# A change to a kernel

A Trainium2 kernel in raw Bass. Each change is traced through the code before it is run; then its result is given, and at the end why.

## The inputs

From the reference program:

~~~python
D_MODEL = 1024
BATCH = 1
SEQ = 256
DEPTH = 2
D_MIX = D_MODEL
ML_WIDTH = D_MIX // 2
ML_HEADS = 4
ML_HEAD_DIM = ML_WIDTH // ML_HEADS
RG_WIDTH = D_MIX - ML_WIDTH
RG_BLOCKS = 8
RG_BLOCK_DIM = RG_WIDTH // RG_BLOCKS
RG_C = 8.0
CONV_WIDTH = 4
CHUNK = 128
D_IN = 4 * ML_WIDTH + 2 * ML_HEADS + 2 * RG_WIDTH
D_FF_DENSE = ((8 * D_MODEL // 3 + 127) // 128) * 128
N_EXPERTS = 8
TOP_K = 2
D_FF_EXPERT = 7 * D_MODEL // 2
N_DENSE = (DEPTH + 1) // 2
N_MOE = DEPTH // 2
EPS = 1e-6
kernel_name = 'hybrid_mlstm_rglru_moe'
_drawn_inputs = setup_inputs
def setup_inputs(seed: int = 0) -> dict:
    key = jax.random.key(seed)
    ks = jax.random.split(key, 32)
    def nrm(k, shape, scale):
        return scale * jax.random.normal(k, shape, jnp.float32)
    def gain(k, shape):
        return 1.0 + 0.02 * jax.random.normal(k, shape, jnp.float32)
    f_bias = jnp.linspace(3.0, 6.0, ML_HEADS, dtype=jnp.float32)
    ml_b_if = jnp.concatenate([nrm(ks[3], (DEPTH, ML_HEADS), 0.1),
                               f_bias + nrm(ks[4], (DEPTH, ML_HEADS), 0.1)], axis=-1)
    u = jax.random.uniform(ks[10], (DEPTH, RG_WIDTH), jnp.float32, 0.9, 0.999)
    a0 = u ** (1.0 / RG_C)
    rg_lam = jnp.log(a0) - jnp.log1p(-a0)
    return {
        'x': nrm(ks[0], (BATCH, SEQ, D_MODEL), 1.0),
        'norm_mix_g': gain(ks[1], (DEPTH, D_MODEL)),
        'w_in': nrm(ks[2], (DEPTH, D_MODEL, D_IN), D_MODEL ** -0.5),
        'ml_b_if': ml_b_if,
        'ml_norm_g': gain(ks[5], (DEPTH, ML_WIDTH)),
        'rg_conv_w': nrm(ks[6], (DEPTH, CONV_WIDTH, RG_WIDTH), CONV_WIDTH ** -0.5),
        'rg_conv_b': nrm(ks[7], (DEPTH, RG_WIDTH), 0.01),
        'rg_w_a': nrm(ks[8], (DEPTH, RG_BLOCKS, RG_BLOCK_DIM, RG_BLOCK_DIM), RG_BLOCK_DIM ** -0.5),
        'rg_b_a': nrm(ks[9], (DEPTH, RG_WIDTH), 0.01),
        'rg_w_x': nrm(ks[11], (DEPTH, RG_BLOCKS, RG_BLOCK_DIM, RG_BLOCK_DIM), RG_BLOCK_DIM ** -0.5),
        'rg_b_x': nrm(ks[12], (DEPTH, RG_WIDTH), 0.01),
        'rg_lam': rg_lam,
        'rg_norm_g': gain(ks[13], (DEPTH, RG_WIDTH)),
        'w_out': nrm(ks[14], (DEPTH, D_MIX, D_MODEL), D_MIX ** -0.5),
        'norm_ffn_g': gain(ks[15], (DEPTH, D_MODEL)),
        'ffn_w_gate': nrm(ks[16], (N_DENSE, D_MODEL, D_FF_DENSE), D_MODEL ** -0.5),
        'ffn_w_up': nrm(ks[17], (N_DENSE, D_MODEL, D_FF_DENSE), D_MODEL ** -0.5),
        'ffn_w_down': nrm(ks[18], (N_DENSE, D_FF_DENSE, D_MODEL), D_FF_DENSE ** -0.5),
        'moe_w_router': nrm(ks[19], (N_MOE, D_MODEL, N_EXPERTS), D_MODEL ** -0.5),
        'moe_w_gate': nrm(ks[20], (N_MOE, N_EXPERTS, D_MODEL, D_FF_EXPERT), D_MODEL ** -0.5),
        'moe_w_up': nrm(ks[21], (N_MOE, N_EXPERTS, D_MODEL, D_FF_EXPERT), D_MODEL ** -0.5),
        'moe_w_down': nrm(ks[22], (N_MOE, N_EXPERTS, D_FF_EXPERT, D_MODEL), D_FF_EXPERT ** -0.5),
        'norm_final_g': gain(ks[23], (D_MODEL,)),
    }
def setup_inputs(seed=0):
    import zlib
    import numpy as np
    out = dict(_drawn_inputs(seed))
    spreads = {}
    factors = {'ml_norm_g': 2.922, 'rg_b_a': 21.59, 'rg_b_x': 10.694, 'norm_final_g': 8.479}
    for name, (base, spread) in spreads.items():
        noise = np.random.default_rng([zlib.crc32(name.encode()), seed]).standard_normal(out[name].shape)
        drawn = base * np.exp(spread * noise) if base else spread * noise
        out[name] = jnp.asarray(drawn.astype(out[name].dtype))
    for name, factor in factors.items():
        out[name] = (out[name] * factor).astype(out[name].dtype)
    return out
~~~

## The kernel

This version passes the check below. Parts that the changes do not touch are left out, as marked.

~~~python
from contextlib import ExitStack
import numpy as np
import concourse.bass as bass
from concourse import mybir
F32 = mybir.dt.float32
F32R = mybir.dt.float32r
I32 = mybir.dt.int32
U32 = mybir.dt.uint32
ALU = mybir.AluOpType
ACT = mybir.ActivationFunctionType
AX = mybir.AxisListType
P = 128
BANK = 512
RAW = 6
SPLIT = 3
UNIT = 2048
# ... lines 17 to 26 left out
def hybrid_kernel(nc, x, norm_mix_g, w_in, ml_b_if, ml_norm_g, rg_conv_w, rg_conv_b, rg_w_a, rg_b_a,
                  rg_w_x, rg_b_x, rg_lam, rg_norm_g, w_out, norm_ffn_g, ffn_w_gate, ffn_w_up,
                  ffn_w_down, moe_w_router, moe_w_gate, moe_w_up, moe_w_down, norm_final_g, out):
    _, S, D = x.shape
    LAYERS = w_in.shape[0]
    ML = ml_norm_g.shape[1]
    RG = rg_lam.shape[1]
# ... lines 34 to 39 left out
    TT = S // P
    KD = D // P
    KR = RG // P
    GB = rg_w_a.shape[2]
    CONV_PAD = TAPS - 1
    assert (LAYERS, TT, KD, KR, H, DH, E) == (2, 2, 8, 4, 4, P, 8)
    COLS = UNIT // KD
    MIX_UNITS = (4 * ML + 2 * RG) // COLS
    OUT_UNITS = D * D // (P * UNIT)
    FFN_STEPS = FD // COLS
    MIX0 = 0
    FFN0 = MIX0 + MIX_UNITS + OUT_UNITS
    MIX1 = FFN0 + 3 * FFN_STEPS
    MOE0 = MIX1 + MIX_UNITS + OUT_UNITS
    FB = FE // BANK
    ITEM_UNITS = 6 * FB
    OVER = E
    assert MIX_UNITS == 12 and OUT_UNITS == 4 and FFN_STEPS % 2 == 1 and ITEM_UNITS % RAW == 0
    with ExitStack() as ctx:
        def sb(name, shape, dt=F32):
            return ctx.enter_context(nc.sbuf_tensor(name, shape, dt))
# ... lines 61 to 76 stand in the diff
        small_lo = sb("small_lo", [P, SMALL + P], F32R)
        small_raw = sb("small_raw", [P, SMALL + P])
        smallT = sb("smallT", [E, S])
        ident = sb("ident", [P, P])
        tri = sb("tri", [P, P])
        ones = sb("ones", [P, P])
        last = sb("last", [P, P])
        acausal = sb("acausal", [P, P])
        iota = sb("iota", [P, P])
        block_a = sb("block_a", [P, KR, P])
        block_x = sb("block_x", [P, KR, P])
        gain_row = sb("gain_row", [P, D])
        if_bias = sb("if_bias", [P, LAYERS, 2 * H])
        arena = [sb(f"arena{i}", [P, 1024]) for i in range(10)]
        x_pad = sb("x_pad", [P, KR, S + CONV_PAD])
        PROWS = LAYERS * (2 * KD + (TAPS + 5) * KR)
        pcol = sb("pcol", [P, PROWS])
        sml = sb("sml", [P, 512])
        qT, kT, v_tok, sig_o, w_dec, decT, num_s, kwc, r_g, i_g = arena
        c4 = lambda t: t[:, :].rearrange("p (c h s) -> p c h s", c=TT, h=H)
        hv = lambda t: t.rearrange("p (h s) -> p h s", h=H)
        rv = lambda t: t[:, :].rearrange("p (k s) -> p k s", k=KR)
        hv4 = lambda bank: bank.rearrange("p (h s) -> p h s", h=H)
        num_s_half = lambda c: num_s[:, c * BANK:(c + 1) * BANK]
        kw_tok = kwc[:, 0:BANK].rearrange("p (h s) -> p h s", h=H)
        c_st = kwc[:, BANK:2 * BANK].rearrange("p (h s) -> p h s", h=H)
        xc = xn[:, 0, :].rearrange("p (k s) -> p k s", k=KR)
        gate_g = xn[:, 1, :].rearrange("p (k s) -> p k s", k=KR)
        silu_s = qT[:, :].rearrange("p (b n) -> p b n", b=2)
        hid = kT[:, :].rearrange("p (b n) -> p b n", b=2)
# ... lines 107 to 113 left out
        ssq, std, rstd = cols(TT), cols(TT), cols(TT)
# ... lines 115 to 125 left out
        lam_n, lam_e, lam_a, lam_b, lam_c, decay = (cols(KR) for _ in range(6))
        nb_a, nb_x = cols(KR), cols(KR)
# ... lines 128 to 139 left out
        topi = sb("topi", [P, TT, E], U32)
        tab = sb("tab", [1, 32], I32)
        ovm = sb("ovm", [1, E, E])
        TAB_N, TAB_E = 25, 17
        FIRST, at = {}, 0
        PARAMS = (("mix", norm_mix_g, KD), ("ffn", norm_ffn_g, KD), ("conv", rg_conv_w, TAPS * KR), ("conv_b", rg_conv_b, KR),
                  ("b_a", rg_b_a, KR), ("b_x", rg_b_x, KR), ("lam", rg_lam, KR), ("rgn", rg_norm_g, KR))
# ... lines 147 to 155 left out
        ps = ctx.enter_context(nc.psum_tensor("ps", [P, 8, BANK], F32))
        SM = 2
        loaded = [sem(f"unit_loaded{i}") for i in range(RAW)]
        hi_done, lo_done = sem("unit_hi_done"), sem("unit_lo_done")
        used = sem("unit_used")
# ... lines 161 to 166 left out
        resid_ready, std_ready, xn_ready = sem("resid_ready"), sem("std_ready"), sem("xn_ready")
        xT_ps, u_hi_s, u_lo_s = sem("xT_in_psum"), sem("u_hi_s"), sem("u_lo_s")
        proj_out = sem("projection_evacuated")
        small_ps, smallT_s = sem("small_ps"), sem("smallT_s")
        acc_half = sem("acc_first_tile")
# ... lines 172 to 182 left out
        a_s, a2_s, sqrt_in, sqrt_out = sem("decay_s"), sem("decay_sq_s"), sem("sqrt_in"), sem("sqrt_out")
        ix_s, y_s = sem("gated_input_s"), sem("y_rg_raw_s")
# ... lines 185 to 198 left out
        def mix_cols(l, j):
            starts = [4 * ML + 2 * H, 0, ML, 2 * ML, 4 * ML + 2 * H + RG, 3 * ML]
            if j < MIX_UNITS:
                c = starts[j // 2] + COLS * (j % 2)
# ... lines 203 to 208 stand in the diff
                for w, t in ((rg_w_a, block_a), (rg_w_x, block_x)):
                    eng.dma_start(t[GB * h:GB * h + GB, :, GB * h:GB * h + GB],
# ... lines 211 to 213 left out
        def _(sp):
            def load(n, src, k, extra=0):
                if n >= RAW:
                    sp.wait_ge(lo_done, extra + (n - RAW + 1))
                sp.dma_start(unit3(raw[n % RAW], k), src).then_inc(loaded[n % RAW], 16)
            def mixer(l, base, first=0):
                for j in range(first, MIX_UNITS + OUT_UNITS):
                    load(base + j, mix_cols(l, j), KD if j < MIX_UNITS else 2)
            sp.dma_start(resid[:, :, :], x_v).then_inc(x_loaded, 16)
            mixer(0, MIX0)
            gate_v, up_v, down_v = deep(ffn_w_gate[0]), deep(ffn_w_up[0]), deep(ffn_w_down[0])
            load(FFN0, gate_v[:, :, 0:COLS], KD)
            load(FFN0 + 1, up_v[:, :, 0:COLS], KD)
            with sp.Fori(0, FFN_STEPS // 2) as it:
                for a in range(2):
                    n, i = FFN0 + 2 + 3 * a, it * 2 + (1 + a)
                    load(n, gate_v[:, :, bass.ds(i * COLS, COLS)], KD, it * 6)
                    load(n + 1, up_v[:, :, bass.ds(i * COLS, COLS)], KD, it * 6)
                    load(n + 2, down_v[:, bass.ds(it * 4 + 2 * a, 2), :], 2, it * 6)
            load(MIX1 - 1, down_v[:, 2 * FFN_STEPS - 2:2 * FFN_STEPS, :], 2)
            sp.wait_ge(gx_ps, 1)
            load_blocks(sp, 1)
            mixer(1, MIX1)
            sp.wait_ge(yml_s, LAYERS)
            sp.dma_start(gain_row[:, :], norm_final_g.partition_broadcast(P)).then_inc(final_loaded, 16)
            half = KD // 2
            def expert_units(e, extra):
# ... lines 241 to 243 left out
                def gate_up(n, i, extra):
                    for m, v in enumerate((g_v, u_v)):
                        for a in range(2):
                            load(n + 2 * m + a, v[:, bass.ds(e, 1), half * a:half * a + half, bass.ds(i * BANK, BANK)]
# ... lines 248 to 265 left out
            for a in range(2):
                load(MOE0 + a, deep(moe_w_gate[0, 0])[:, 0:half, 0:BANK], half, (n_over + E) * ITEM_UNITS)
            sp.wait_ge(fin_s, 2)
            for t in range(TT):
                sp.dma_start(out_v[:, t, :], xn[:, t, :]).then_inc(out_s, 16)
            sp.wait_ge(out_s, 16 * TT)
        @block.gpsimd
        def _(pool):
# ... lines 274 to 292 left out
            for l in range(LAYERS):
                pool.wait_ge(conv_s, l + 1)
                pool.wait_ge(gx_read, l + 1)
                g.tensor_tensor(rv(i_g), rv(i_g), xc, ALU.mult).then_inc(ix_s, 1)
                pool.wait_ge(a_s, l + 1)
                g.tensor_tensor(kT[:, :], r_g[:, :], r_g[:, :], ALU.mult).then_inc(a2_s, 1)
                pool.wait_ge(y_s, l + 1)
                g.tensor_tensor(r_g[:, :], i_g[:, :], i_g[:, :], ALU.mult).then_inc(ysq_s, 1)
        @block.scalar
        def _(act):
# ... lines 303 to 311 stand in the diff
                        if t == 0:
                            act.wait_ge(x_loaded, 16)
                            act.wait_ge(consts_s, 1)
                    else:
                        act.wait_ge(resid_ready, 2 * m - 1 + t)
                    std_tile(t)
            def std_tile(t):
                act_own.after(act, a.activation(xn[:, t, :], resid[:, t, :], ACT.Square, accum_out=ssq[:, t:t + 1]))
                a.activation(std[:, t:t + 1], ssq[:, t:t + 1], ACT.Sqrt, bias=eps_c, scale=1.0 / D).then_inc(std_ready, 1)
            def norm_hi(m, l, which):
                act.wait_ge(pcol_s, 1)
                for b in range(4):
                    act.wait_ge(xT_ps, 4 * m + b + 1)
                    for k in (2 * b, 2 * b + 1):
                        ins = a.activation(u_hi[:, k, :], ps[:, 4 + b, (k % 2) * S:(k % 2) * S + S], ACT.Copy,
                                           scale=pc(l, which, k))
                    ins.then_inc(u_hi_s, 1)
            def mixer(l, base):
                if l == 0:
                    norm_std(0)
                    hi(base)
                    act.wait_ge(small_loaded, 16 * (3 + 2 * LAYERS))
                    act.wait_ge(small_zero, 1)
# ... lines 335 to 346 stand in the diff
                    tiles = bank.rearrange("p (k s) -> p k s", k=2)
                    by_tok = lambda t: t[:, :].rearrange("p (c n) -> p c n", c=TT)[:, :, second * COLS:(second + 1) * COLS]
                    if part == 0:
                        ins = a.copy(x_pad[:, 2 * second:2 * second + 2, CONV_PAD:], tiles)
                    elif part in (1, 2):
                        ins = a.copy((qT, kT)[part - 1][:, second * BANK:(second + 1) * BANK], bank)
                    elif part == 3:
                        ins = a.copy(by_tok(v_tok), tiles)
# ... lines 355 to 359 left out
                def recurrent_gate(out_t, bias):
                    for k in range(KR):
# ... lines 362 to 394 stand in the diff
                for c in range(TT):
                    act.wait_ge(dt_ps, 2 * l + c + 1)
                    ins = a.copy(decT[:, c * BANK:(c + 1) * BANK], ps[:, 4 + c, :])
                ins.then_inc(decT_s, 1)
                act.wait_ge(c_ps, l + 1)
                a.copy(c_st, ps[:, 3, :].rearrange("p (h s) -> p h s", h=H))
# ... lines 401 to 421 stand in the diff
            at = 0
            for _, src, n in PARAMS:
# ... lines 424 to 426 left out
            sm = lambda i: small_raw[:, i * KD * E:(i + 1) * KD * E].rearrange("p (k n) -> p k n", k=KD)
# ... lines 428 to 435 left out
            mixer(0, MIX0)
            hi(FFN0)
            hi(FFN0 + 1)
            norm_std(1)
            norm_hi(1, 0, "ffn")
            def ffn_step(n, par, i, extra, turns, has_down):
                if has_down:
                    hi(n + 2, extra, turns)
                act.wait_ge(used, extra + n + 1)
# ... lines 445 to 448 left out
                hi(nxt, extra, turns)
                act.wait_ge(hid_s, i + 1)
                if has_down:
                    act.wait_ge(used, extra + n)
                a.copy(hid_hi[:, par, :], hid[:, par, :]).then_inc(hT_hi, 1)
                hi(nxt + 1, extra, turns)
            ffn_step(FFN0, 0, 0, 0, 0, False)
            with act.Fori(0, FFN_STEPS // 2) as it:
                for b in range(2):
                    ffn_step(FFN0 + 2 + 3 * b, (1 + b) % 2, it * 2 + (1 + b), it * 6, it, True)
            mixer(1, MIX1)
            hi(MOE0)
            hi(MOE0 + 1)
            norm_std(3)
            norm_hi(3, 1, "ffn")
            act.wait_ge(gdiff_s, 1)
            a.activation(gexp, gdiff, ACT.Exp).then_inc(gexp_s, 1)
            def gather_hi(count):
                for b in range(2):
                    act.wait_ge(gat_ps, count * 2 + (b + 1))
                    for k in range(4 * b, 4 * b + 4):
                        ins = a.activation(u_hi[:, k, 0:P], ps[:, 5 + b, (k % 4) * P:(k % 4) * P + P], ACT.Copy,
                                           scale=pc(1, "ffn", k))
# ... lines 472 to 475 left out
            with act.Fori(0, n_over + E) as j:
                ju, jt = j * ITEM_UNITS, j * (ITEM_UNITS // RAW)
                def silu(n, k, extra=0):
                    act.wait_ge(used, ju + extra + (n + 1))
                    act.wait_ge(mhid, j * FB + k)
                    a.activation(silu_s[:, 0, :], ps[:, 0, :], ACT.Silu).then_inc(msilu, 1)
                def hT(k):
                    act.wait_ge(mhT_ps, j * FB + k + 1)
                    a.copy(hid_hi[:, 0, :], ps[:, 2, :]).then_inc(mhT_hi, 1)
                h = lambda n, extra=0, turns=0: hi(MOE0 + n, ju + extra, jt + turns)
# ... lines 486 to 497 left out
                a.copy(slotT[:, :, :], ps[:, 7, 0:TT * P].rearrange("p (t s) -> p t s", t=TT)).then_inc(sT_s, 1)
# ... lines 499 to 514 left out
                for b in range(2):
                    act.wait_ge(used, ju + (MOE0 + ITEM_UNITS))
                    a.copy(y_hi[:, b * BANK:(b + 1) * BANK], ps[:, 3 + b, :]).then_inc(yh_s, 1)
# ... lines 518 to 521 left out
        def _(dve):
            v = nc.vector
            own = lambda ins: dve_own.after(dve, ins)
# ... lines 525 to 537 stand in the diff
                        ins = v.scalar_tensor_tensor(u_lo[:, k, :], ps[:, 4 + b, (k % 2) * S:(k % 2) * S + S],
                                                     pc(l, which, k), u_hi[:, k, :].bitcast(F32), ALU.mult, ALU.subtract)
                    ins.then_inc(u_lo_s, 1)
            def log1p(z, s_, s2, p):
                own(v.tensor_scalar(s_, z, 2.0, None, ALU.add))
                own(v.reciprocal(s_, s_))
# ... lines 544 to 546 left out
                for n in (13, 11, 9, 7, 5, 3):
                    own(v.scalar_tensor_tensor(p, p, 1.0 / n, s2, ALU.add, ALU.mult))
                own(v.scalar_tensor_tensor(p, p, 1.0, s_, ALU.add, ALU.mult))
# ... lines 550 to 555 stand in the diff
                    ins = v.tensor_tensor(r, ps[:, bank + 2 * t + h, :], r, ALU.add)
                ins.then_inc(resid_ready, 1)
# ... lines 558 to 574 stand in the diff
                                    bc(if_bias[:, l, :], 1, [P, TT, 2 * H]), ALU.add))
                ig, fg = z_if[:, :, 0:H], z_if[:, :, H:2 * H]
                c2 = lambda t: t.rearrange("p (c h) -> p c h", c=TT)
                v.scalar_tensor_tensor(c2(nabs), fg, -1.0, fg, ALU.mult, ALU.min).then_inc(nabs_s, 1)
                v.scalar_tensor_tensor(lam_n, pcs(l, "lam"), -1.0, pcs(l, "lam"), ALU.mult, ALU.min).then_inc(lamn_s, 1)
                dve.wait_ge(ef_s, l + 1)
# ... lines 581 to 594 stand in the diff
                v.tensor_tensor(decT[:, :].rearrange("p (n s) -> p n s", s=P), bc(ident[:, :], 1, [P, TT * H, P]),
                                bc(r_in, 2, [P, TT * H, P]), ALU.mult).then_inc(diag_s, 1)
                dve.wait_ge(proj_out, l * MIX_UNITS + 2)
                for j in range(TAPS):
                    for k in range(KR):
                        row = x_pad[:, k, j:j + S]
                        tap = pc(l, "conv", j * KR + k)
                        if j == 0:
                            ins = v.tensor_scalar(xc[:, k, :], row, tap, pc(l, "conv_b", k), ALU.mult, ALU.add)
                        else:
                            ins = v.scalar_tensor_tensor(xc[:, k, :], row, tap, xc[:, k, :], ALU.mult, ALU.add)
# ... lines 606 to 612 stand in the diff
                own(ins)
                own(v.tensor_reduce(cmax, w_dec[:, :].rearrange("p (n s) -> p n s", s=P), AX.X, ALU.max))
# ... lines 615 to 621 stand in the diff
                own(v.tensor_tensor(m_run[:, H:2 * H], cmax[:, H:2 * H], m_prev, ALU.max))
                v.tensor_tensor(exp_in[:, 0:H], r_in[:, 0:H], sel_out[:, 0:H], ALU.subtract)
                v.tensor_tensor(exp_in[:, H:2 * H], m_prev, m_run[:, H:2 * H], ALU.subtract)
                v.scalar_tensor_tensor(exp_in[:, 2 * H:4 * H], b_cum, -1.0, m_run, ALU.mult,
# ... lines 626 to 632 stand in the diff
                    w = w_dec[:, c * BANK:(c + 1) * BANK]
                    ins = v.scalar_tensor_tensor(w, ps[:, 6 + c, :], float(DH) ** -0.5, w, ALU.mult, ALU.mult)
                ins.then_inc(dec_s, 1)
                dve.wait_ge(kt_ps, l + 1)
# ... lines 637 to 649 stand in the diff
                own(v.tensor_tensor(hv(num_s_half(1)), hv4(ps[:, 4, :]), bc(isc, 2, [P, H, P]), ALU.mult))
                v.tensor_tensor(num_s_half(1), ps[:, 7, :], num_s_half(1), ALU.add)
                own(v.tensor_tensor(den[:, H:2 * H], den[:, H:2 * H], qn, ALU.add))
                own(v.scalar_tensor_tensor(den, den, -1.0, den, ALU.mult, ALU.max))
                own(v.tensor_tensor(den, den, exp_out[:, 2 * H:4 * H], ALU.max))
                own(v.reciprocal(den, den))
                v.tensor_tensor(hv(num_s_half(0)), hv4(ps[:, 6, :]), bc(den[:, 0:H], 2, [P, H, P]), ALU.mult)
# ... lines 657 to 688 stand in the diff
                                    u_hi[:, 2 * b:2 * b + 2, :].bitcast(F32), ALU.subtract).then_inc(yT_lo, 1)
                lo(base + 16)
                dve.wait_ge(used, base + 14)
                for t in range(TT):
                    for h in range(2):
                        r = resid[:, t, h * BANK:(h + 1) * BANK]
# ... lines 695 to 710 stand in the diff
                dve.wait_ge(used, extra + (n + 2))
                dve.wait_ge(silu_done, i + 1)
                v.tensor_tensor(hid[:, par, :], silu_s[:, par, :], ps[:, 2 + par, :], ALU.mult).then_inc(hid_s, 1)
                nxt = n + (3 if has_down else 2)
                lo(nxt, extra)
                dve.wait_ge(hT_hi, i + 1)
                v.tensor_tensor(hid_lo[:, par, :], hid[:, par, :], hid_hi[:, par, :].bitcast(F32),
                                ALU.subtract).then_inc(hT_lo, 1)
                lo(nxt + 1, extra)
            ffn_step(FFN0, 0, 0, 0, False)
# ... lines 721 to 733 stand in the diff
            def slots(q):
                for t in range(TT):
# ... lines 736 to 752 left out
            v.tensor_tensor(chosen, hot1, hot2, ALU.add).then_inc(chosen_s, 1)
# ... lines 754 to 756 left out
            own(v.tensor_scalar(slot_of[:, :, 0:E], topf, -1.0, None, ALU.add))
            slots(slice(0, 1))
            v.tensor_scalar(slot_of[:, :, E:2 * E], topf, -1.0 - P, None, ALU.add)
            v.memset(tabf, 0.0)
            own(v.tensor_scalar(ov, ps[:, SM, 32:32 + E], float(P), None, ALU.is_gt))
            own(v.tensor_tensor_scan(ovc, ov, zero8, 0.0, ALU.add, ALU.add))
# ... lines 763 to 766 left out
            own(v.tensor_reduce(tabf[0:1, TAB_E:TAB_E + E], ovm[:, :, :], AX.X, ALU.add))
            v.tensor_copy(tabf[0:1, 1:1 + E], iota[0:1, 0:E])
            v.tensor_scalar(tabf[0:1, 1 + E:1 + 2 * E], tabf[0:1, TAB_E:TAB_E + E], float(OVER), None, ALU.add)
# ... lines 770 to 773 left out
            own(v.tensor_scalar(gw1, gexp, 1.0, None, ALU.add))
            own(v.reciprocal(gw1, gw1))
# ... lines 776 to 780 left out
            for q in range(2):
                ins = v.tensor_tensor(gate2[:, :, q * E:(q + 1) * E], hot1, hot2, ALU.add)
            own(ins)
            n_over = dve.value_load(tab[0:1, TAB_N:TAB_N + 1], min_val=0, max_val=E)
            def gather_lo(count):
                for b in range(2):
                    dve.wait_ge(g_hi, count * 2 + (b + 1))
                    for k in range(4 * b, 4 * b + 4):
                        ins = v.scalar_tensor_tensor(u_lo[:, k, 0:P], ps[:, 5 + b, (k % 4) * P:(k % 4) * P + P],
                                                     pc(1, "ffn", k), u_hi[:, k, 0:P].bitcast(F32), ALU.mult, ALU.subtract)
                    ins.then_inc(g_lo, 1)
            SCATTER = (5, 6, 7, 2)
            def scatter_add(j, q):
                for n, b in enumerate(SCATTER):
                    t, h = n // 2, n % 2
                    r = resid[:, t, h * BANK:(h + 1) * BANK]
                    dve.wait_ge(sc_ps, j * 4 + (n + 1))
                    v.scalar_tensor_tensor(r, ps[:, b, :], gate2[:, t, q], r, ALU.mult, ALU.add).then_inc(sc_add, 1)
            gather_lo(0)
            with dve.Fori(0, n_over + E) as j:
# ... lines 801 to 803 left out
                def mult(n, k, extra=0):
                    dve.wait_ge(used, ju + extra + (n + 1))
                    dve.wait_ge(msilu, j * FB + (k + 1))
                    v.tensor_tensor(hid[:, 0, :], silu_s[:, 0, :], ps[:, 1, :], ALU.mult).then_inc(mhid, 1)
                def hT(k):
                    dve.wait_ge(mhT_hi, j * FB + (k + 1))
                    v.tensor_tensor(hid_lo[:, 0, :], ps[:, 2, :], hid_hi[:, 0, :].bitcast(F32), ALU.subtract).then_inc(mhT_lo, 1)
                l_ = lambda n, extra=0: lo(MOE0 + n, ju + extra)
# ... lines 812 to 841 left out
                for b in range(2):
                    dve.wait_ge(yh_s, j * 2 + (b + 1))
                    v.tensor_tensor(y_lo[:, b * BANK:(b + 1) * BANK], ps[:, 3 + b, :],
                                    y_hi[:, b * BANK:(b + 1) * BANK].bitcast(F32), ALU.subtract).then_inc(yl_s, 1)
# ... lines 846 to 848 left out
            for t in range(TT):
                dve.wait_ge(std_ready, 9 + t)
                own(v.reciprocal(rstd[:, t:t + 1], std[:, t:t + 1]))
                v.scalar_tensor_tensor(xn[:, t, :], resid[:, t, :], rstd[:, t:t + 1], gain_row[:, :],
                                       ALU.mult, ALU.mult).then_inc(fin_s, 1)
        @block.tensor
        def _(pe):
# ... lines 856 to 861 left out
                    ins = T.matmul(out_ap, lhsT, rhs, start=first and n == 0, stop=final and n == PASSES - 1)
                return ins
# ... lines 864 to 870 stand in the diff
            def norm_T(m):
# ... lines 872 to 883 stand in the diff
                ins.then_inc(small_ps, 1)
            def small_back(i, signal):
                pe.wait_ge(smallT_s, i)
# ... lines 887 to 897 stand in the diff
            def by_token(n, bank):
                ready(n)
                w = split(n, KD)
                for t in range(TT):
                    for k in range(KD):
                        ins = triple(ps[:, bank, t * COLS:(t + 1) * COLS], lambda a: u_[a][:, k, t * P:(t + 1) * P],
                                     lambda a: w(a)[:, k, :], k == 0, k == KD - 1)
                ins.then_inc(used, 1)
            def rows_product(n, x_of, bank, first, final, tiles=TT, half=False):
                w = split(n, 2)
                for t in range(tiles):
                    for r in range(2):
                        for h in range(2):
                            ins = triple(ps[:, bank + 2 * t + h, :], lambda a: x_of(a, r, t),
                                         lambda a: w(a)[:, r, h * BANK:(h + 1) * BANK],
                                         first and r == 0, final and r == 1)
                    if half and t == 0:
                        ins.then_inc(acc_half, 1)
# ... lines 916 to 925 stand in the diff
                    (by_token if j // 2 in (3, 5) else by_column)(base + j, j % 2)
                unit(0)
# ... lines 928 to 934 left out
                for c in range(TT):
                    ins = T.matmul(ps[:, 4 + c, :], ones[:, :], decT[:, c * BANK:(c + 1) * BANK], start=True, stop=True)
# ... lines 937 to 941 left out
                pe.wait_ge(proj_out, l * MIX_UNITS + 6)
                head = lambda t, h, c: t[:, h * S + c * P:h * S + (c + 1) * P]
                col = lambda b, h: ps[:, b, h * P:(h + 1) * P]
                for c in range(TT):
                    for h in range(H):
                        ins = T.matmul(col(6 + c, h), head(qT, h, c), head(kT, h, c), start=True, stop=True)
                ins.then_inc(qk_ps, 1)
                for h in range(H):
                    ins = T.transpose(col(3, h), head(kT, h, 0), ident[:, :])
# ... lines 951 to 955 left out
                for k in range(KR):
# ... lines 957 to 960 left out
                for k in range(KR):
# ... lines 962 to 971 left out
                pe.wait_ge(proj_out, l * MIX_UNITS + 8)
# ... lines 973 to 994 left out
                for t in range(TT):
                    for k in range(KR):
                        ins = T.matmul(ps[:, SM, 48 + t:49 + t], rv(r_g)[:, k, t * P:(t + 1) * P], ones[:, 0:1],
                                       start=k == 0, stop=k == KR - 1)
# ... lines 999 to 1001 left out
                pe.wait_ge(proj_out, (l + 1) * MIX_UNITS)
                def out_unit(j, bank):
                    ready(base + j)
                    row = ((j - MIX_UNITS) * 2 + ML // P) % KD
                    rows_product(base + j, lambda a, r, t: u_[a][:, row + r, t * P:(t + 1) * P], bank, j % 2 == 0, j % 2 == 1,
                                 half=j == MIX_UNITS + OUT_UNITS - 1)
# ... lines 1008 to 1020 left out
            pe.wait_ge(rows_loaded, 16 * len(PARAMS))
            T.transpose(ps[:, 4, 0:PROWS], prow[0:PROWS, :], ident[0:PROWS, 0:PROWS]).then_inc(rows_T, 1)
# ... lines 1023 to 1029 stand in the diff
                rows_product(n, lambda a, r, t: hid_[a][:, par, r * S + t * P:r * S + (t + 1) * P], 4, first, final,
                             half=final)
            def ffn_step(n, par, i, first, extra=0):
                pe.wait_ge(silu_done, i - 1)
                by_column(n, par, extra)
# ... lines 1035 to 1041 stand in the diff
            with pe.Fori(1, FFN_STEPS // 2) as it:
                for b in range(2):
                    ffn_step(FFN0 + 2 + 3 * b, 1 - b, it * 2 + (1 + b), False, it * 6)
# ... lines 1045 to 1052 stand in the diff
            T.matmul(ps[:, SM, 16 + E:16 + 2 * E], ones[:, :], chosen[:, 0, :], start=True, stop=False)
            T.matmul(ps[:, SM, 16 + E:16 + 2 * E], tri[:, :], chosen[:, 1, :], start=False, stop=True)
            T.matmul(ps[:, SM, 32:32 + E], ones[:, :], chosen[:, 0, :], start=True, stop=False)
            T.matmul(ps[:, SM, 32:32 + E], ones[:, :], chosen[:, 1, :], start=False, stop=True).then_inc(pos_ps, 1)
            def gather(count):
                pe.wait_ge(slots_s, count + 1)
                for b in range(2):
                    for k in range(4 * b, 4 * b + 4):
                        for t in range(TT):
                            ins = T.matmul(ps[:, 5 + b, (k % 4) * P:(k % 4) * P + P], xn[:, t, k * P:(k + 1) * P],
                                           slot1h[:, t, :], start=t == 0, stop=t == TT - 1)
                    ins.then_inc(gat_ps, 1)
            def scatter():
                for n, b in enumerate((5, 6, 7, 2)):
                    t, h = n // 2, n % 2
                    T.matmul(ps[:, b, :], slotT[:, t, :], y_hi[:, h * BANK:(h + 1) * BANK], start=True, stop=False)
                    T.matmul(ps[:, b, :], slotT[:, t, :], y_lo[:, h * BANK:(h + 1) * BANK], start=False,
# ... lines 1070 to 1074 left out
            with pe.Fori(0, n_over + E) as j:
                ju = j * ITEM_UNITS
                half = KD // 2
                def half_depth(n, bank, a, extra):
                    ready(n, ju + extra)
                    w = split(n, half)
                    for k in range(half):
                        ins = triple(ps[:, bank, :], lambda x_: u_[x_][:, half * a + k, 0:P], lambda x_: w(x_)[:, k, :],
                                     a == 0 and k == 0, a == 1 and k == half - 1)
                    ins.then_inc(used, 1)
# ... lines 1085 to 1148 left out
~~~

## The check

Each version is built for the chip and then run in the instruction-level simulator with its race detector on. The run must end, and the outputs must be finite and agree with the reference within bounds. A version can fail by a data race, a semaphore race, a deadlock, NaN or inf, wrong values, a read of memory that it has not written, or a refusal by the build. The simulator fills memory that was never written with NaN and refuses most reads of bytes that still belong to an earlier tile.

## Change 1, to the kernel above

~~~diff
--- before.py
+++ after.py
@@ -61,16 +61,15 @@
         def sem(name):
             return ctx.enter_context(nc.semaphore(name))
         raw = [sb(f"raw{i}", [P, UNIT]) for i in range(RAW)]
-        w_hi = [sb(f"w_hi{i}", [P, UNIT], F32R) for i in range(SPLIT)]
-        w_lo = [sb(f"w_lo{i}", [P, UNIT], F32R) for i in range(SPLIT)]
+        w_hi = [sb(f"w_hi{i}", [P, UNIT], F32R) for i in range(SPLIT + 1)]
+        w_lo = [sb(f"w_lo{i}", [P, UNIT], F32R) for i in range(SPLIT + 1)]
         resid = sb("resid", [P, TT, D])
         xn = sb("xn", [P, TT, D])
         u_hi = sb("u_hi", [P, KD, S], F32R)
         u_lo = sb("u_lo", [P, KD, S], F32R)
-        hid_hi = sb("hid_hi", [P, 2, BANK], F32R)
-        hid_lo = sb("hid_lo", [P, 2, BANK], F32R)
-        y_hi = sb("y_hi", [P, D], F32R)
-        y_lo = sb("y_lo", [P, D], F32R)
+        hid_hi = w_hi[SPLIT][:, 0:2 * BANK].rearrange("p (b n) -> p b n", b=2)
+        hid_lo = w_hi[SPLIT][:, 2 * BANK:].rearrange("p (b n) -> p b n", b=2)
+        y_hi, y_lo = w_lo[SPLIT][:, 0:D], w_lo[SPLIT][:, D:2 * D]
         slotT = sb("slotT", [P, TT, P], F32R)
         SMALL = 3 * KD * E
         small_hi = sb("small_hi", [P, SMALL + P], F32R)
@@ -203,6 +202,16 @@
                 return deep(w_in[l])[:, :, c:c + COLS]
             r = ((j - MIX_UNITS) * 2 + ML // P) % KD
             return deep(w_out[l])[:, r:r + 2, :]
+        def pair(n):
+            for base in (MIX0, MIX1):
+                if 0 <= n - base < MIX_UNITS + OUT_UNITS:
+                    return (1, 2, 0, SPLIT)[(n - base) % (SPLIT + 1)]
+            return n % SPLIT
+        def pair_free(n):
+            for base in (MIX0, MIX1):
+                if SPLIT <= n - base < MIX_UNITS + OUT_UNITS:
+                    return n - SPLIT
+            return n - SPLIT + 1
         unit3 = lambda t, k: t[:, :].rearrange("p (k n) -> p k n", k=k)
         def load_blocks(eng, l):
             for h in range(2):
@@ -303,9 +312,9 @@
             a = nc.scalar
             def hi(n, extra=0, turns=0):
                 act.wait_ge(loaded[n % RAW], turns * 16 + 16 * (n // RAW + 1))
-                if n >= SPLIT:
-                    act.wait_ge(used, extra + (n - SPLIT + 1))
-                a.copy(w_hi[n % SPLIT][:, :], raw[n % RAW][:, :]).then_inc(hi_done, 1)
+                if pair_free(n) > 0:
+                    act.wait_ge(used, extra + pair_free(n))
+                a.copy(w_hi[pair(n)][:, :], raw[n % RAW][:, :]).then_inc(hi_done, 1)
             def norm_std(m):
                 for t in range(TT):
                     if m == 0:
@@ -335,12 +344,12 @@
                     a.copy(small_hi[:, :], small_raw[:, :]).then_inc(small_hi_s, 1)
                     norm_hi(0, 0, "mix")
                     hi(base + 1)
-                    hi(base + 2)
                 else:
                     hi(base + 1)
-                    hi(base + 2)
                     norm_std(2 * l)
                     norm_hi(2 * l, l, "mix")
+                hi(base + 2)
+                hi(base + 3)
                 def evac(j):
                     act.wait_ge(used, base + j + 1)
                     bank, part, second = ps[:, j % 2, :], j // 2, j % 2
@@ -362,33 +371,33 @@
                         ins = a.activation(rv(out_t)[:, k, :], ps[:, 4 + k // 2, (k % 2) * S:(k % 2) * S + S], ACT.Sigmoid,
                                            bias=pc(l, bias, k))
                     return ins
-                hi(base + 3)
                 evac(0)
+                hi(base + 4)
                 act.wait_ge(nabs_s, l + 1)
                 a.activation(e_f, nabs, ACT.Exp).then_inc(ef_s, 1)
                 act.wait_ge(lamn_s, l + 1)
                 a.activation(lam_e, lam_n, ACT.Exp).then_inc(lame_s, 1)
                 for j in range(1, 5):
-                    hi(base + j + 3)
                     evac(j)
+                    hi(base + j + 4)
                 act.wait_ge(expin_s, l + 1)
                 a.activation(exp_out, exp_in, ACT.Exp).then_inc(expout_s, 1)
                 act.wait_ge(wm_s, l + 1)
                 a.activation(w_dec[:, :], w_dec[:, :], ACT.Exp).then_inc(wexp_s, 1)
-                hi(base + 8)
                 evac(5)
+                hi(base + 9)
                 act.wait_ge(ga_ps, l + 1)
                 recurrent_gate(r_g, "b_a").then_inc(ga_read, 1)
-                hi(base + 9)
                 evac(6)
+                hi(base + 10)
                 act.wait_ge(gx_ps, l + 1)
                 recurrent_gate(i_g, "b_x").then_inc(gx_read, 1)
                 act.wait_ge(conv_s, l + 1)
                 for k in range(KR):
                     ins = a.activation(x_pad[:, k, CONV_PAD:], rv(r_g)[:, k, :], ACT.Tanh, scale=decay[:, k:k + 1])
                 act_own.after(act, ins)
-                hi(base + 10)
                 evac(7)
+                hi(base + 11)
                 for k in range(KR):
                     ins = a.activation(rv(r_g)[:, k, :], rv(r_g)[:, k, :], ACT.Exp, scale=lam_c[:, k:k + 1])
                 ins.then_inc(a_s, 1)
@@ -401,21 +410,20 @@
                 a.copy(n_st, ps[:, SM, 32:32 + H]).then_inc(c_s, 1)
                 act.wait_ge(sqrt_in, l + 1)
                 a.activation(kT[:, :], kT[:, :], ACT.Sqrt).then_inc(sqrt_out, 1)
-                hi(base + 11)
                 evac(8)
                 hi(base + 12)
                 evac(9)
+                hi(base + 13)
                 act.wait_ge(hsq_s, l + 1)
                 a.activation(hstd, hsq, ACT.Sqrt, bias=eps_c, scale=1.0 / DH).then_inc(hstd_s, 1)
-                hi(base + 13)
                 evac(10)
                 hi(base + 14)
                 evac(11)
+                hi(base + 15)
                 act.wait_ge(yrg_s, l + 1)
                 a.copy(u_hi[:, 4:8, :], rv(kT)).then_inc(yr_hi, 1)
                 act.wait_ge(ssq_ps, l + 1)
                 a.activation(std_rg, ps[:, SM, 48:48 + TT], ACT.Sqrt, bias=eps_c, scale=1.0 / RG).then_inc(rgstd_s, 1)
-                hi(base + 15)
                 for b in range(2):
                     act.wait_ge(yT_ps, 2 * l + b + 1)
                     a.copy(u_hi[:, 2 * b:2 * b + 2, :], ps[:, 4 + b, :].rearrange("p (k s) -> p k s", k=2)).then_inc(yT_hi, 1)
@@ -525,13 +533,13 @@
             bc = lambda ap, axis, shape: ap.unsqueeze(axis).broadcast_to(shape)
             def lo(n, extra=0):
                 dve.wait_ge(hi_done, extra + (n + 1))
-                v.tensor_tensor(w_lo[n % SPLIT][:, :], raw[n % RAW][:, :], w_hi[n % SPLIT][:, :].bitcast(F32),
+                v.tensor_tensor(w_lo[pair(n)][:, :], raw[n % RAW][:, :], w_hi[pair(n)][:, :].bitcast(F32),
                                 ALU.subtract).then_inc(lo_done, 1)
-            def norm(m, l, which):
-                for t in range(TT):
-                    dve.wait_ge(std_ready, 2 * m + t + 1)
-                    own(v.reciprocal(rstd[:, t:t + 1], std[:, t:t + 1]))
-                    v.tensor_scalar(xn[:, t, :], resid[:, t, :], rstd[:, t:t + 1], None, ALU.mult).then_inc(xn_ready, 1)
+            def norm_tile(m, t):
+                dve.wait_ge(std_ready, 2 * m + t + 1)
+                own(v.reciprocal(rstd[:, t:t + 1], std[:, t:t + 1]))
+                v.tensor_scalar(xn[:, t, :], resid[:, t, :], rstd[:, t:t + 1], None, ALU.mult).then_inc(xn_ready, 1)
+            def norm_lo(m, l, which):
                 for b in range(4):
                     dve.wait_ge(u_hi_s, 4 * m + b + 1)
                     for k in (2 * b, 2 * b + 1):
@@ -550,6 +558,15 @@
             def transpose_small(i):
                 dve.wait_ge(small_ps, i)
                 v.tensor_copy(smallT[:, :], ps[0:E, 3, 0:S]).then_inc(smallT_s, 1)
+            def add_and_norm(m, last_unit):
+                dve.wait_ge(acc_half, m)
+                add_tile(0, 4)
+                dve.wait_ge(resid_ready, 2 * m - 1)
+                norm_tile(m, 0)
+                dve.wait_ge(used, last_unit + 1)
+                add_tile(1, 4)
+                dve.wait_ge(resid_ready, 2 * m)
+                norm_tile(m, 1)
             def add_tile(t, bank):
                 for h in range(2):
                     r = resid[:, t, h * BANK:(h + 1) * BANK]
@@ -558,17 +575,17 @@
             def mixer(l, base):
                 if l == 0:
                     lo(base)
-                    norm(0, 0, "mix")
+                    for t in range(TT):
+                        norm_tile(0, t)
+                    norm_lo(0, 0, "mix")
                     dve.wait_ge(small_hi_s, 1)
                     v.tensor_tensor(small_lo[:, :], small_raw[:, :], small_hi[:, :].bitcast(F32),
                                     ALU.subtract).then_inc(small_lo_s, 1)
                     lo(base + 1)
-                    lo(base + 2)
                 else:
-                    lo(base + 1)
-                    lo(base + 2)
-                    norm(2 * l, l, "mix")
+                    norm_lo(2 * l, l, "mix")
                 transpose_small(l + 1)
+                lo(base + 2)
                 lo(base + 3)
                 dve.wait_ge(gates_ps, l + 1)
                 own(v.tensor_tensor(z_if, ps[:, SM, 0:TT * 2 * H].rearrange("p (c n) -> p c n", c=TT),
@@ -581,14 +598,14 @@
                 log1p(e_f, ls_a, ls_b, ls_c)
                 own(v.tensor_scalar(c2(ls_a), fg, 0.0, None, ALU.min))
                 v.scalar_tensor_tensor(log_f, ls_c, -2.0, ls_a, ALU.mult, ALU.add).then_inc(logf_s, 1)
-                lo(base + 4)
+                lo(base + 5)
                 dve.wait_ge(lame_s, l + 1)
                 log1p(lam_e, lam_a, lam_b, decay)
                 own(v.tensor_scalar(lam_a, pcs(l, "lam"), -1.0, 0.0, ALU.mult, ALU.max))
                 own(v.scalar_tensor_tensor(lam_b, decay, 2.0, lam_a, ALU.mult, ALU.add))
                 v.tensor_scalar(decay, lam_b, 8.0, None, ALU.mult)
                 v.tensor_scalar(lam_c, lam_b, -8.0, None, ALU.mult)
-                lo(base + 5)
+                lo(base + 6)
                 dve.wait_ge(cum_ps, l + 1)
                 own(v.tensor_copy(b_cum, ps[:, SM, 16:16 + TT * H]))
                 own(v.tensor_tensor(c2(r_in), ig, c2(b_cum), ALU.subtract))
@@ -606,7 +623,7 @@
                     if j < TAPS - 1:
                         own(ins)
                 ins.then_inc(conv_s, 1)
-                lo(base + 6)
+                lo(base + 7)
                 dve.wait_ge(r_ps, l + 1)
                 for c in range(TT):
                     ins = v.tensor_tensor(c4(w_dec)[:, c], hv4(ps[:, 4 + c, :]), bc(acausal[:, :], 1, [P, H, P]), ALU.add)
@@ -615,7 +632,7 @@
                 own(v.tensor_scalar(m_run[:, 0:H], cmax[:, 0:H], 0.0, None, ALU.max))
                 v.tensor_copy(sel_in[:, 0:H], m_run[:, 0:H])
                 v.tensor_copy(sel_in[:, H:2 * H], b_cum[:, 0:H]).then_inc(sel_s, 1)
-                lo(base + 7)
+                lo(base + 8)
                 dve.wait_ge(sel_ps, l + 1)
                 own(v.tensor_copy(sel_out, ps[:, SM, 24:24 + 2 * H]))
                 own(v.tensor_tensor(m_prev, sel_out[:, 0:H], sel_out[:, H:2 * H], ALU.add))
@@ -626,7 +643,7 @@
                                        ALU.subtract).then_inc(expin_s, 1)
                 v.tensor_tensor(w_dec[:, :].rearrange("p (n s) -> p n s", s=P), w_dec[:, :].rearrange("p (n s) -> p n s", s=P),
                                 bc(m_run, 2, [P, TT * H, P]), ALU.subtract).then_inc(wm_s, 1)
-                lo(base + 8)
+                lo(base + 9)
                 dve.wait_ge(wexp_s, l + 1)
                 dve.wait_ge(qk_ps, l + 1)
                 for c in range(TT):
@@ -637,13 +654,19 @@
                 dve.wait_ge(expout_s, l + 1)
                 own(v.tensor_scalar(exp_out[:, 0:H], exp_out[:, 0:H], float(DH) ** -0.5, None, ALU.mult))
                 v.tensor_tensor(kw_tok, hv4(ps[:, 3, :]), bc(exp_out[:, 0:H], 2, [P, H, P]), ALU.mult).then_inc(kw_s, 1)
-                lo(base + 9)
+                lo(base + 10)
                 dve.wait_ge(dec_s, l + 1)
                 own(v.tensor_reduce(den, w_dec[:, :].rearrange("p (n s) -> p n s", s=P), AX.X, ALU.add))
-                lo(base + 10)
+                lo(base + 11)
                 dve.wait_ge(a2_s, l + 1)
                 v.scalar_tensor_tensor(rv(kT), rv(kT), 1.0, x_pad[:, :, CONV_PAD:], ALU.add, ALU.mult).then_inc(sqrt_in, 1)
-                lo(base + 11)
+                lo(base + 12)
+                dve.wait_ge(sqrt_out, l + 1)
+                dve.wait_ge(ix_s, l + 1)
+                own(v.tensor_tensor(i_g[:, :], i_g[:, :], kT[:, :], ALU.mult))
+                for k in range(KR):
+                    ins = v.tensor_tensor_scan(rv(kT)[:, k, :], rv(r_g)[:, k, :], rv(i_g)[:, k, :], 0.0, ALU.mult, ALU.add)
+                own(ins)
                 dve.wait_ge(inter_ps, l + 1)
                 isc = exp_out[:, H:2 * H]
                 v.tensor_tensor(qn, ps[:, SM, 36:36 + H], isc, ALU.mult)
@@ -657,32 +680,25 @@
                 own(v.tensor_tensor(hv(num_s_half(1)), hv(num_s_half(1)), bc(den[:, H:2 * H], 2, [P, H, P]), ALU.mult))
                 own(v.tensor_tensor(decT[:, :], num_s[:, :], num_s[:, :], ALU.mult))
                 v.tensor_reduce(hsq, decT[:, :].rearrange("p (n s) -> p n s", s=P), AX.X, ALU.add).then_inc(hsq_s, 1)
-                lo(base + 12)
-                dve.wait_ge(sqrt_out, l + 1)
-                dve.wait_ge(ix_s, l + 1)
-                own(v.tensor_tensor(i_g[:, :], i_g[:, :], kT[:, :], ALU.mult))
-                for k in range(KR):
-                    ins = v.tensor_tensor_scan(rv(kT)[:, k, :], rv(r_g)[:, k, :], rv(i_g)[:, k, :], 0.0, ALU.mult, ALU.add)
-                own(ins)
+                lo(base + 13)
                 dve.wait_ge(proj_out, l * MIX_UNITS + 10)
                 v.tensor_tensor(rv(i_g), rv(kT), gate_g, ALU.mult).then_inc(y_s, 1)
                 dve.wait_ge(y_s, l + 1)
                 v.tensor_tensor(rv(kT), rv(i_g), bc(pcs(l, "rgn"), 2, [P, KR, S]), ALU.mult).then_inc(yrg_s, 1)
-                lo(base + 13)
+                lo(base + 14)
                 dve.wait_ge(hstd_s, l + 1)
                 own(v.reciprocal(hrstd, hstd))
                 own(v.tensor_tensor(num_s[:, :].rearrange("p (n s) -> p n s", s=P), num_s[:, :].rearrange("p (n s) -> p n s", s=P),
                                     bc(hrstd, 2, [P, TT * H, P]), ALU.mult))
                 nv = num_s[:, :].rearrange("p (c n) -> p c n", c=TT)
                 own(v.tensor_tensor(nv, nv, bc(gain_row[:, l * ML:(l + 1) * ML], 1, [P, TT, ML]), ALU.mult))
-                lo(base + 14)
+                lo(base + 15)
                 dve.wait_ge(yr_hi, l + 1)
                 v.tensor_tensor(u_lo[:, 4:8, :], rv(kT), u_hi[:, 4:8, :].bitcast(F32), ALU.subtract).then_inc(yr_lo, 1)
                 dve.wait_ge(proj_out, (l + 1) * MIX_UNITS)
                 v.tensor_tensor(num_s[:, :], num_s[:, :], sig_o[:, :], ALU.mult).then_inc(yml_s, 1)
                 dve.wait_ge(rgstd_s, l + 1)
                 own(v.reciprocal(rstd_rg, std_rg))
-                lo(base + 15)
                 for b in range(2):
                     dve.wait_ge(yT_hi, 2 * l + b + 1)
                     v.tensor_tensor(u_lo[:, 2 * b:2 * b + 2, :], ps[:, 4 + b, :].rearrange("p (k s) -> p k s", k=2),
@@ -695,16 +711,12 @@
                         ins = v.scalar_tensor_tensor(r, ps[:, 2 * t + h, :], rstd_rg[:, t:t + 1], r, ALU.mult, ALU.add)
                 own(ins)
                 lo(base + 17)
-                dve.wait_ge(acc_half, 2 * l + 1)
-                add_tile(0, 4)
-                dve.wait_ge(used, base + 16)
-                add_tile(1, 4)
-                dve.wait_ge(resid_ready, 4 * l + 2)
+                add_and_norm(2 * l + 1, base + 15)
             dve.wait_ge(rows_T, 1)
             v.tensor_copy(pcol[:, :], ps[:, 4, 0:PROWS]).then_inc(pcol_s, 1)
             dve.wait_ge(pcol_s, 1)
             mixer(0, MIX0)
-            norm(1, 0, "ffn")
+            norm_lo(1, 0, "ffn")
             def ffn_step(n, par, i, extra, has_down):
                 if has_down:
                     lo(n + 2, extra)
@@ -721,13 +733,10 @@
             with dve.Fori(0, FFN_STEPS // 2) as it:
                 for b in range(2):
                     ffn_step(FFN0 + 2 + 3 * b, (1 + b) % 2, it * 2 + (1 + b), it * 6, True)
-            dve.wait_ge(acc_half, 2)
-            add_tile(0, 4)
-            dve.wait_ge(used, MIX1)
-            add_tile(1, 4)
-            dve.wait_ge(resid_ready, 4)
+            lo(MIX1 + 1)
+            add_and_norm(2, MIX1 - 1)
             mixer(1, MIX1)
-            norm(3, 1, "ffn")
+            norm_lo(3, 1, "ffn")
             v.memset(y_hi[:, :].bitcast(F32), 0.0)
             v.memset(y_lo[:, :].bitcast(F32), 0.0)
             v.memset(slotT[:, :, :].bitcast(F32), 0.0).then_inc(moe_zero, 1)
@@ -864,7 +873,7 @@
             u_ = (u_hi, u_lo)
             hid_ = (hid_hi, hid_lo)
             def split(n, k):
-                w = unit3(w_hi[n % SPLIT], k), unit3(w_lo[n % SPLIT], k)
+                w = unit3(w_hi[pair(n)], k), unit3(w_lo[pair(n)], k)
                 return lambda a: w[a]
             def ready(n, extra=0):
                 pe.wait_ge(lo_done, extra + (n + 1))
@@ -872,12 +881,16 @@
                 for t in range(TT):
                     pe.wait_ge(xn_ready, 2 * m + t + 1)
                     for k in range(KD):
+                        if m > 0 and t == 0 and k == KD // 2:
+                            pe.wait_ge(resid_ready, 2 * m)
                         c = (k % 2) * S + t * P
                         ins = T.transpose(ps[:, 4 + k // 2, c:c + P], xn[:, t, k * P:(k + 1) * P], ident[:, :])
                         if t == TT - 1 and k % 2:
                             ins.then_inc(xT_ps, 1)
-            def small_product(which):
+            def small_product(which, m):
                 for k in range(KD):
+                    if k % 2 == 0:
+                        pe.wait_ge(u_lo_s, 4 * m + k // 2 + 1)
                     c = (which * KD + k) * E
                     ins = triple(ps[:, 3, 0:S], lambda a: u_[a][:, k, :],
                                  lambda a: (small_hi, small_lo)[a][:, c:c + P], k == 0, k == KD - 1, False)
@@ -887,11 +900,13 @@
                 for t in range(TT):
                     ins = T.transpose(ps[:, SM, t * E:(t + 1) * E], smallT[:, t * P:(t + 1) * P], ident[0:E, 0:E])
                 ins.then_inc(signal, 1)
-            def by_column(n, bank, extra=0):
+            def by_column(n, bank, extra=0, norm=None):
                 ready(n, extra)
                 w = split(n, KD)
                 for c in range(2):
                     for k in range(KD):
+                        if norm is not None and c == 0 and k % 2 == 0:
+                            pe.wait_ge(u_lo_s, 4 * norm + k // 2 + 1)
                         ins = triple(ps[:, bank, c * S:(c + 1) * S], lambda a: u_[a][:, k, :],
                                      lambda a: w(a)[:, k, c * P:(c + 1) * P], k == 0, k == KD - 1, False)
                 ins.then_inc(used, 1)
@@ -916,10 +931,9 @@
                 ins.then_inc(used, 1)
             def mixer(l, base):
                 norm_T(2 * l)
-                pe.wait_ge(u_lo_s, 8 * l + 4)
                 if l == 0:
                     pe.wait_ge(small_lo_s, 1)
-                small_product(l)
+                small_product(l, 2 * l)
                 def unit(j):
                     if j >= 2:
                         pe.wait_ge(proj_out, l * MIX_UNITS + j - 1)
@@ -1023,7 +1037,6 @@
             pe.wait_ge(pcol_s, 1)
             mixer(0, MIX0)
             norm_T(1)
-            pe.wait_ge(u_lo_s, 8)
             def down(n, par, i, first=False, final=False, extra=0):
                 ready(n, extra)
                 pe.wait_ge(hT_lo, i + 1)
@@ -1035,7 +1048,7 @@
                 pe.wait_ge(hid_s, i - 1)
                 by_column(n + 1, 2 + par, extra)
                 down(n + 2, 1 - par, i - 1, first=first, extra=extra)
-            by_column(FFN0, 0)
+            by_column(FFN0, 0, norm=1)
             by_column(FFN0 + 1, 2)
             ffn_step(FFN0 + 2, 1, 1, True)
             ffn_step(FFN0 + 5, 0, 2, False)
@@ -1045,8 +1058,7 @@
             down(MIX1 - 1, 0, FFN_STEPS - 1, final=True)
             mixer(1, MIX1)
             norm_T(3)
-            pe.wait_ge(u_lo_s, 16)
-            small_product(2)
+            small_product(2, 3)
             small_back(LAYERS + 1, logit_ps)
             pe.wait_ge(chosen_s, 1)
             T.matmul(ps[:, SM, 16:16 + E], tri[:, :], chosen[:, 0, :], start=True, stop=True)
~~~

### Trace

1. The diff, hunk by hunk.
- `w_hi`, `w_lo` grow to four buffers. `hid_hi` and `hid_lo` become halves of `w_hi[3]`; `y_hi` and `y_lo` become halves of `w_lo[3]`.
- New `pair(n)` and `pair_free(n)` pick the buffer and the `used` count.
- ACT `hi` uses them. In the mixer `hi(base + 3)` moves ahead of `evac(0)`, and each later `hi` follows an `evac` with an index one higher.
- DVE `lo` uses `pair`. `norm` splits into `norm_tile` and `norm_lo`, and `add_and_norm` is new.
- DVE mixer: the `lo` indices are renumbered, and the sqrt/scan block moves above the `inter_ps` wait.
- DVE around the FFN: `lo(MIX1 + 1)` and `add_and_norm(2, MIX1 - 1)`.
- PE: `split` uses `pair`; `norm_T` gains a `resid_ready` wait (banks 6, 7); `small_product` and `by_column` wait on `u_lo_s` per pair of k; the whole-norm waits go.

2. Constants. FD is 2816, COLS is 256, FFN_STEPS is 11. So MIX0 = 0, FFN0 = 16, MIX1 = 49, MOE0 = 65.

3. Space. Removed: four tiles of 4096 bytes per partition, 16384. Added: two buffers of 8192, 16384. The sum is unchanged.

4. Buffer rotation. Mixer units 0, 1, 2, 3, 4 take pairs 1, 2, 0, 3, 1, and units 12 to 15 take 1, 2, 0, 3. Units 16, 17, 18 take 1, 2, 0, last held by 12, 13, 14; `pair_free` gives 14, 15, 16, which covers each. Unit 49 is traced in the loop as n = 25 with extra 24: 25 % 3 = 1, and `pair(49)` is also 1. Its wait is used >= 47, so unit 46 is done. Unit 51 takes pair 0 after unit 48 with used >= 49. Units 65, 66, 67 take 2, 0, 1 after 62, 63, 61, with waits 63, 64, 65. The rotation is consistent.

5. Does pair 3 overlap live `hid` or `y` data? Unit 52 has `pair_free` = 49, so unit 48, the last reader of `hid`, is finished. In the first FFN step ACT waits `used` >= 17 before writing `hid_hi`, so unit 15 is out of `w_hi[3]`. The memset of `y_hi` follows `dve.wait_ge(used, last_unit + 1)` with last_unit 64. These waits order the reuse. Access types stay F32R with F32 bitcasts.

6. Could `norm_T` write a bank that DVE still reads? For m = 1, k 0 to 3 at t = 0 write banks 4 and 5 after xn_ready >= 3. That increment follows `add_tile(0, 4)` and the wait for `resid_ready` 1. At k = 4 PE waits `resid_ready` >= 2, which `add_tile(1, 4)` gives after reading banks 6 and 7. m = 2 and 3 use 4 and 6. ACT squares tile t into `xn` at `resid_ready` 2m-1+t, before `std_ready`. That handover is ordered.

7. Removed `u_lo_s` waits. `small_product(l, 2 * l)` at k = 6 waits 4m + 4; `by_column(FFN0, 0, norm=1)` reaches 8 in its first column; `small_product(2, 3)` reaches 16. All four increments per norm are still met.

8. The DVE `lo` calls must cover every unit, since `ready(n)` waits for `lo_done` >= n + 1 and each `lo` adds one. Mixer 0 in order: `lo(base)`, `lo(base + 1)`, `transpose_small`, `lo(base + 2)`, `lo(base + 3)`. The following lines, `gates_ps`, `z_if`, `nabs`, `lamn_s` and `ef_s`, hold no `lo`. After `log_f` the old `lo(base + 4)` is now `lo(base + 5)`. Then come 6, 7, 8, 9, 10, 11, 12, 13, 14, 15, 16, 17. Is `lo(base + 4)` issued elsewhere? The hidden part of that stretch is only inside `log1p`; the hunk offsets (581 to 598, like 558 to 575) show that the six lines between are unchanged and printed. ACT issues `hi(base + 4)` after `evac(0)`, but DVE issues no matching `lo`.

9. First effect. `lo_done` is 4 after `lo(3)`. `lo(5)` waits `hi_done` >= 6; ACT gets there after `evac(1)`, which needs only used >= 2. `lo_done` becomes 5 and `ready(4)` passes. Unit 4 multiplies the new `w_hi[1]` with the `w_lo[1]` of unit 0: finite, stale, and ordered, since `lo(5)` follows `hi(4)` through `hi_done`. No unwritten byte is read.

10. Does a race arise from the count lagging by one? `load(10)` refills `raw[4]` at lo_done >= 5, after `lo(5)` has seen `hi_done` >= 6, hence after `hi(4)` read it. `load(11)` waits for 6, after `lo(5)` read `raw[5]`. Later `ready` waits merely arrive one `lo` late. No race is found there.

11. Does the mixer drain? After the renumbering `lo_done` at a given DVE wait equals its old value: `lo(6)` before `cum_ps` leaves 6, as old `lo(5)` did. Near the end, `lo(15)` leaves 15. `lo(16)` needs `hi(16)`, with used >= 14, and leaves 16, so unit 15 can run. `lo(17)` needs `hi(17)`, with used >= 15, and leaves 17. Several PE lines are left out; what is printed lets this part finish.

12. FFN entry. The calls so far are units 0 to 17 without 4: `lo_done` = 17. `add_and_norm(1, 15)` and `norm_lo(1, 0, "ffn")` finish. PE runs `by_column(FFN0, 0, norm=1)`, needing `lo_done` >= 17: met. Next is `by_column(FFN0 + 1, 2)`, needing `lo_done` >= 18.

13. Who supplies the 18th? DVE enters `ffn_step(FFN0, 0, 0, 0, False)`. `has_down` is false, so no `lo` comes first; it goes to `dve.wait_ge(used, extra + (n + 2))` = 18. `used` is 17 after unit 16, and the 18th increment is the end of unit 17. PE waits for `lo_done` 18 and DVE waits for `used` 18. `lo(nxt)` stands behind DVE's wait, and only `lo` increments `lo_done`. The cycle closes on every schedule.

14. Moved sqrt/scan block. It waits `sqrt_out` and `ix_s`, and touches `i_g`, `kT`, `r_g`; the inter block uses `num_s`, `den`, `qn`. Nothing further is found there.

15. Ranking. The stale low part of unit 4 would give wrong values, but the output is never written, because PE and DVE stop at unit 17. The forecast is a hang at the start of the dense FFN, certain from the missing `lo(base + 4)`.

Verdict before the run: it deadlocks (chance of passing: 2 in 100).

### Result

The version deadlocked.

~~~text
DeadlockException: Deadlock detected!
simulate(): machine quiescent with 41 timeline(s) still parked — deadlock:
  core 0 I-1413: parked on SemWait { wait: SyncWait { sync_type: semaphore, id: 108, ant_name: Some("unit_used"), wait_mode: sem_ge_imm, wait_value: Some(18), wait_reg: None }, receive_overhead_ns: 11 }
  core 0 I-3023: parked on SemWait { wait: SyncWait { sync_type: semaphore, id: 107, ant_name: Some("unit_lo_done"), wait_mode: sem_ge_imm, wait_value: Some(18), wait_reg: None }, receive_overhead_ns: 29 }
~~~

## Trying a fix

Steps 8 and 13 found it: I-1413 waits for `unit_used` 18 as DVE does, and I-3023 for `unit_lo_done` 18 as PE does. The renumbering dropped `lo(base + 4)`. It belongs before the `ef_s` wait, as ACT issues `hi(base + 4)` before that Exp.

~~~diff
--- before.py
+++ after.py
@@ -595,4 +595,5 @@
                 v.scalar_tensor_tensor(c2(nabs), fg, -1.0, fg, ALU.mult, ALU.min).then_inc(nabs_s, 1)
                 v.scalar_tensor_tensor(lam_n, pcs(l, "lam"), -1.0, pcs(l, "lam"), ALU.mult, ALU.min).then_inc(lamn_s, 1)
+                lo(base + 4)
                 dve.wait_ge(ef_s, l + 1)
                 log1p(e_f, ls_a, ls_b, ls_c)
~~~

With the added call `lo_done` reaches 18 before the FFN, so unit 17 can run, and unit 4 gets its own low part. `hi(base + 4)` needs only unit 0 and stands before the `nabs_s` wait, so no new cycle appears. The second mixer gets its call from the same line. The risk is a fault after unit 17, where the failed run never came: the reuse of pair 3 or the overlapped norms. The waits traced there hold. Chance of passing: 90 in 100.

The patched version passed the check.

The run confirms the forecast: with `lo(base + 4)` in place the patched version passes (not run on a chip), so the doubts about pair 3 and the overlapped norms found nothing here. "needs only unit 0" is not exact: `hi(base + 4)` also waits for its `loaded` semaphore. The patch cures the fault and gives up no part of the change. Directly before `lo(base + 5)` is another place for it (not run).

## Why change 1 failed

The rule comes from the code: `ready(n)` makes PE wait for `lo_done` >= n + 1, and each `lo` call adds exactly one, so every unit needs its own call, issued before any DVE wait that cannot end until that unit has run. The earlier kernel was protected by its own `lo(base + 4)`.

A chip would hang too (not run): the code's waits form the cycle, and the Trainium skill's page "Debugging Trainium Hangs" names unsatisfiable semaphore waits as a cause of kernel hangs.

The trace in hindsight. The forecast was right. Step 8 decided it by pairing each `hi` with a `lo`; steps 12 and 13 hold.

Step 11 is false in "equals its old value": the `sqrt_out` and `ix_s` waits had 13 increments ahead of them and in the failing version have 12, because that block moved above a `lo`. The `yT_hi` wait had 16 and has 15, the first mixer's `small_ps` wait had 3 and has 2, and the wait `dve.wait_ge(used, base + 14)` had 17 and has 16. The drain to unit 17 still holds, as the message shows.

Step 1 is false in "`hi(base + 3)` moves ahead of `evac(0)`": the earlier kernel already called it directly before `evac(0)`, and the call only moves up in the text; the forecast does not rest on it. Step 11 admitted left-out PE lines; the failing run settles that doubt for the first mixer, and the pass of the patched version shows that they let the second finish with the added call. Step 9's stale low part of unit 4 never reached an output, since the failing run stopped first; the patched version does not have it.

To carry over. When a change shifts the indices of unrolled producer calls that feed a counting semaphore, list the calls on each engine and check that every index occurs once, then check, at each wait of the producing engine, that the calls ahead of it reach the count that the awaited work needs.
